# FFN gate/up duo rebuilt with a seeded PSUM bank and reordered weight stream, and piecewise reload of the residual before the last down projection

A Trainium2 kernel in Tile, reviewed for correctness before it was run.

## The reference

~~~python
import math
import jax, jax.numpy as jnp
from jax import lax
import numpy as np
D_MODEL = 2048
BATCH = 1
SEQ = 256
DEPTH = 2
N_A_LAYERS = DEPTH // 2
N_B_LAYERS = DEPTH - N_A_LAYERS
GLA_HEADS = 4
GLA_DK = D_MODEL // 2
GLA_DV = D_MODEL
GLA_HK = GLA_DK // GLA_HEADS
GLA_HV = GLA_DV // GLA_HEADS
GATE_RANK = 16
GATE_TAU = 16.0
GLA_CHUNK = 64
GLA_IN = 2 * GLA_DK + 2 * GLA_DV + GATE_RANK
DIFF_HEADS = 8
DIFF_HD = D_MODEL // DIFF_HEADS // 2
Q_BLOCK = 128
LAMBDA_INIT_STD = 0.1
REL_BUCKETS = 32
REL_MAX_EXACT = REL_BUCKETS // 2
REL_MAX_DIST = 128
D_FF = ((8 * D_MODEL // 3 + 255) // 256) * 256
EPS = 1e-6
kernel_name = "yoco_gla_diffattn_hybrid"
def rmsnorm(x, g):
    xf = x.astype(jnp.float32)
    y = xf * lax.rsqrt(jnp.mean(xf * xf, axis=-1, keepdims=True) + EPS)
    return (y * g.astype(jnp.float32)).astype(x.dtype)
def swiglu(h, w_gate_up, w_down):
    gate, up = jnp.split(h @ w_gate_up, 2, axis=-1)
    return (jax.nn.silu(gate) * up) @ w_down
def _to_chunks(t, n_heads, head_dim):
    b, s, _ = t.shape
    return t.reshape(b, s // GLA_CHUNK, GLA_CHUNK, n_heads, head_dim).transpose(0, 3, 1, 2, 4)
def gla_mixer(h, w_in, w_fgate, b_fgate, g_norm, w_out):
    b, s, _ = h.shape
    f32 = jnp.float32
    proj = h @ w_in
    q, k, v, r, g_lr = jnp.split(
        proj, [GLA_DK, 2 * GLA_DK, 2 * GLA_DK + GLA_DV, 2 * GLA_DK + 2 * GLA_DV], axis=-1)
    log_a = jax.nn.log_sigmoid((g_lr @ w_fgate + b_fgate).astype(f32)) / GATE_TAU
    q = _to_chunks(q.astype(f32), GLA_HEADS, GLA_HK) * (GLA_HK ** -0.5)
    k = _to_chunks(k.astype(f32), GLA_HEADS, GLA_HK)
    v = _to_chunks(v.astype(f32), GLA_HEADS, GLA_HV)
    bcum = jnp.cumsum(_to_chunks(log_a, GLA_HEADS, GLA_HK), axis=-2)
    b_last = bcum[..., -1:, :]
    q_dec = q * jnp.exp(bcum)
    k_inv = k * jnp.exp(-bcum)
    k_end = k * jnp.exp(b_last - bcum)
    causal = jnp.tril(jnp.ones((GLA_CHUNK, GLA_CHUNK), dtype=bool))
    att = jnp.where(causal, jnp.einsum('bhncd,bhnjd->bhncj', q_dec, k_inv), 0.0)
    o_intra = jnp.einsum('bhncj,bhnje->bhnce', att, v)
    def step(state, xs):
        qd, ke, vc, dec = xs
        o = jnp.einsum('bhcd,bhde->bhce', qd, state)
        state = dec[..., None] * state + jnp.einsum('bhcd,bhce->bhde', ke, vc)
        return state, o
    xs = (jnp.moveaxis(q_dec, 2, 0), jnp.moveaxis(k_end, 2, 0), jnp.moveaxis(v, 2, 0),
          jnp.moveaxis(jnp.exp(b_last[..., 0, :]), 2, 0))
    state0 = jnp.zeros((b, GLA_HEADS, GLA_HK, GLA_HV), f32)
    _, o_inter = lax.scan(step, state0, xs)
    o = o_intra + jnp.moveaxis(o_inter, 0, 2)
    o = o.transpose(0, 2, 3, 1, 4).reshape(b, s, GLA_HEADS, GLA_HV)
    gate = jax.nn.silu(r.astype(f32)).reshape(b, s, GLA_HEADS, GLA_HV)
    o = rmsnorm(o, g_norm) * gate
    return o.reshape(b, s, GLA_DV).astype(h.dtype) @ w_out
def t5_bucket(dist):
    n = jnp.maximum(dist, 0)
    nf = jnp.maximum(n, 1).astype(jnp.float32)
    large = REL_MAX_EXACT + (jnp.log(nf / REL_MAX_EXACT) / math.log(REL_MAX_DIST / REL_MAX_EXACT)
                             * (REL_BUCKETS - REL_MAX_EXACT)).astype(jnp.int32)
    large = jnp.minimum(large, REL_BUCKETS - 1)
    return jnp.where(n < REL_MAX_EXACT, n, large)
def shared_kv(x, kv_norm_g, w_kv):
    b, s, _ = x.shape
    k, v = jnp.split(rmsnorm(x, kv_norm_g) @ w_kv, 2, axis=-1)
    k = k.astype(jnp.float32).reshape(b, s, DIFF_HEADS, 2, DIFF_HD).transpose(0, 2, 3, 1, 4)
    v = v.astype(jnp.float32).reshape(b, s, DIFF_HEADS, 2 * DIFF_HD).transpose(0, 2, 1, 3)
    return k, v
def diff_mixer(h, k_sh, v_sh, rel_bias_table, w_q, lam_q1, lam_k1, lam_q2, lam_k2,
               subln_g, w_out, lambda_init):
    b, s, _ = h.shape
    f32 = jnp.float32
    q = (h @ w_q).astype(f32).reshape(b, s, DIFF_HEADS, 2, DIFF_HD) * (DIFF_HD ** -0.5)
    n_blk = s // Q_BLOCK
    q_blocks = q.reshape(b, n_blk, Q_BLOCK, DIFF_HEADS, 2, DIFF_HD).transpose(1, 0, 3, 4, 2, 5)
    lam = (jnp.exp(jnp.sum(lam_q1.astype(f32) * lam_k1.astype(f32)))
           - jnp.exp(jnp.sum(lam_q2.astype(f32) * lam_k2.astype(f32))) + lambda_init)
    table = rel_bias_table.astype(f32)
    k_pos = jnp.arange(s)
    def attend(args):
        qb, start = args
        scores = jnp.einsum('bhmqd,bhmkd->bhmqk', qb, k_sh)
        dist = (start + jnp.arange(Q_BLOCK))[:, None] - k_pos[None, :]
        bias = jnp.take(table, t5_bucket(dist), axis=0)
        scores = scores + jnp.transpose(bias, (2, 0, 1))[None, :, None]
        scores = jnp.where(dist >= 0, scores, -jnp.inf)
        p = jax.nn.softmax(scores, axis=-1)
        a = p[:, :, 0] - lam * p[:, :, 1]
        return jnp.einsum('bhqk,bhke->bhqe', a, v_sh)
    o = lax.map(attend, (q_blocks, jnp.arange(n_blk) * Q_BLOCK))
    o = o.transpose(1, 0, 3, 2, 4).reshape(b, s, DIFF_HEADS, 2 * DIFF_HD)
    o = rmsnorm(o, subln_g) * (1.0 - lambda_init)
    return o.reshape(b, s, D_MODEL).astype(h.dtype) @ w_out
def setup_inputs(seed: int = 0) -> dict:
    key = jax.random.key(seed)
    ks = jax.random.split(key, 24)
    f32 = jnp.float32
    def nrm(k, shape, scale):
        return jax.random.normal(k, shape, f32) * scale
    def gain(k, shape):
        return 1.0 + 0.05 * jax.random.normal(k, shape, f32)
    return {
        "x": nrm(ks[0], (BATCH, SEQ, D_MODEL), 1.0),
        "rel_bias_table": nrm(ks[1], (REL_BUCKETS, DIFF_HEADS), 0.5),
        "kv_norm_g": gain(ks[2], (D_MODEL,)),
        "w_kv": nrm(ks[3], (D_MODEL, 2 * D_MODEL), D_MODEL ** -0.5),
        "gla_w_in": nrm(ks[4], (N_A_LAYERS, D_MODEL, GLA_IN), D_MODEL ** -0.5),
        "gla_w_fgate": nrm(ks[5], (N_A_LAYERS, GATE_RANK, GLA_DK), GATE_RANK ** -0.5),
        "gla_b_fgate": nrm(ks[6], (N_A_LAYERS, GLA_DK), 0.1),
        "gla_norm_g": gain(ks[7], (N_A_LAYERS, GLA_HV)),
        "gla_w_out": nrm(ks[8], (N_A_LAYERS, GLA_DV, D_MODEL), GLA_DV ** -0.5),
        "diff_w_q": nrm(ks[9], (N_B_LAYERS, D_MODEL, D_MODEL), D_MODEL ** -0.5),
        "diff_lam_q1": nrm(ks[10], (N_B_LAYERS, DIFF_HD), LAMBDA_INIT_STD),
        "diff_lam_k1": nrm(ks[11], (N_B_LAYERS, DIFF_HD), LAMBDA_INIT_STD),
        "diff_lam_q2": nrm(ks[12], (N_B_LAYERS, DIFF_HD), LAMBDA_INIT_STD),
        "diff_lam_k2": nrm(ks[13], (N_B_LAYERS, DIFF_HD), LAMBDA_INIT_STD),
        "diff_subln_g": gain(ks[14], (N_B_LAYERS, 2 * DIFF_HD)),
        "diff_w_out": nrm(ks[15], (N_B_LAYERS, D_MODEL, D_MODEL), D_MODEL ** -0.5),
        "pre_mix_g": gain(ks[16], (DEPTH, D_MODEL)),
        "post_mix_g": gain(ks[17], (DEPTH, D_MODEL)),
        "pre_ffn_g": gain(ks[18], (DEPTH, D_MODEL)),
        "post_ffn_g": gain(ks[19], (DEPTH, D_MODEL)),
        "ffn_w_gate_up": nrm(ks[20], (DEPTH, D_MODEL, 2 * D_FF), D_MODEL ** -0.5),
        "ffn_w_down": nrm(ks[21], (DEPTH, D_FF, D_MODEL), D_FF ** -0.5),
    }
def reference(x, rel_bias_table, kv_norm_g, w_kv, gla_w_in, gla_w_fgate, gla_b_fgate,
              gla_norm_g, gla_w_out, diff_w_q, diff_lam_q1, diff_lam_k1, diff_lam_q2,
              diff_lam_k2, diff_subln_g, diff_w_out, pre_mix_g, post_mix_g, pre_ffn_g,
              post_ffn_g, ffn_w_gate_up, ffn_w_down):
    k_sh = None
    v_sh = None
    for i in range(DEPTH):
        h = rmsnorm(x, pre_mix_g[i])
        if i < N_A_LAYERS:
            mix = gla_mixer(h, gla_w_in[i], gla_w_fgate[i], gla_b_fgate[i],
                            gla_norm_g[i], gla_w_out[i])
        else:
            if i == N_A_LAYERS:
                k_sh, v_sh = shared_kv(x, kv_norm_g, w_kv)
            j = i - N_A_LAYERS
            lambda_init = 0.8 - 0.6 * math.exp(-0.3 * i)
            mix = diff_mixer(h, k_sh, v_sh, rel_bias_table, diff_w_q[j], diff_lam_q1[j],
                             diff_lam_k1[j], diff_lam_q2[j], diff_lam_k2[j], diff_subln_g[j],
                             diff_w_out[j], lambda_init)
        x = x + rmsnorm(mix, post_mix_g[i])
        f = swiglu(rmsnorm(x, pre_ffn_g[i]), ffn_w_gate_up[i], ffn_w_down[i])
        x = x + rmsnorm(f, post_ffn_g[i])
    return x
_drawn_inputs = setup_inputs
def setup_inputs(seed=0):
    import zlib
    import numpy as np
    out = dict(_drawn_inputs(seed))
    spreads = {}
    factors = {}
    for name, (base, spread) in spreads.items():
        noise = np.random.default_rng([zlib.crc32(name.encode()), seed]).standard_normal(out[name].shape)
        drawn = base * np.exp(spread * noise) if base else spread * noise
        out[name] = __import__('jax').numpy.asarray(drawn.astype(out[name].dtype))
    for name, factor in factors.items():
        out[name] = (out[name] * factor).astype(out[name].dtype)
    return out
~~~

## The kernel before

This version passed the check below.

Parts that the change does not touch are left out, as marked.

~~~python
import math
from contextlib import ExitStack, contextmanager
import numpy as np
import concourse.bass as bass
import concourse.tile as tile
from concourse import mybir
from concourse._compat import with_exitstack
from concourse.masks import make_identity
F32 = mybir.dt.float32
F32R = mybir.dt.float32r
U8 = mybir.dt.uint8
AF = mybir.ActivationFunctionType
ALU = mybir.AluOpType
AX = mybir.AxisListType
P = 128
D = 2048
SEQ = 256
KT = D // P
C = 512
D_FF = 5632
GLA_HEADS = 4
GLA_DK = 1024
GATE_RANK = 16
RANKS = 3 * GATE_RANK
GATE_TAU = 16.0
CHUNK = 64
DIFF_HEADS = 8
DIFF_HD = 128
REL_BUCKETS = 32
REL_MAX_EXACT = 16
REL_MAX_DIST = 128
EPS = 1e-6
NEG = -1.0e30
LAMBDA_INIT = 0.8 - 0.6 * math.exp(-0.3 * 1)
FF_GROUPS = ((0, 1), (2, 3), (4, 5), (6, 7), (8,), (9, 10))
FAST_MIX = (0, 2, 4, 6)
FAST_FFN = (0, 2, 3, 4, 5, 6)
FAST_SECOND = (0, 2, 4, 6)
FAST_OUT = (0, 2, 3, 5)
FAST_V = (0, 2, 4, 5)
SKEW, LAST_SKEW = 7, 8
CHAIN = (3, 4, 5, 6)
FIRST_X = {1: [(1, 0), (0, 1)], 3: [(1, 1)], 5: [(0, 2)], 7: [(1, 2)], 9: [(0, 3)], 11: [(1, 3)]}
NRAW, NRING = 5, 9
EARLY_BEHIND, LATE_BEHIND, DOWN_BEHIND, GATE_BEHIND = 3, 3, 0, 0
NEW_SUMS = ('w_g',)
V_BEGIN, V_EVERY, V_Q = 16, 3, 1
def ffn_pairs(c):
    return FAST_SECOND if c == 1 else FAST_FFN
def ffn_steps():
    steps, waiting = [], []
    for grp in FF_GROUPS:
        for n, c in enumerate(grp):
            steps.append(("up", c))
            if waiting and (n or len(grp) > 1):
                steps.append(waiting.pop(0))
        if len(grp) == 1:
            steps.append(waiting.pop(0))
            waiting.append(("down", grp, (0, 1, 2, 3)))
        else:
            steps.append(("down", grp, (0, 1)))
            waiting.append(("down", grp, (2, 3)))
    return steps + waiting
def down_order(grp, chunks):
    if len(grp) == 2 and chunks == (0, 1):
        return [(c, half + s) for half in (0, 2) for c in chunks for s in range(2)]
    return [(c, s) for c in chunks for s in range(2 * len(grp))]
def weight_stream():
    out = []
    def chunk(name, n, ns=8, s0=0):
        out.extend((name, (n, s0 + s), "plain") for s in range(ns))
    def block(name, n):
        out.extend((name, (n, s), "plain") for s in range(2))
    def duo(c1, c2, fast):
        for s in range(8):
            if s in fast:
                out.extend(("duo", (c1, c2, s), kind) for kind in ("a", "b", "c", "d"))
            else:
                out.extend((name, (n, s), "plain") for name, n in (c1, c2))
    def ffn(i):
        for kind, which, *chunks in ffn_steps():
            if kind == "down":
                out.extend((f"w_d{i}", (c, 2 * which[0] + s), "plain") for c, s in down_order(which, *chunks))
            elif which == 0:
                chunk(f"w_gu{i}", 0)
                chunk(f"w_gu{i}", 11)
            else:
                duo((f"w_gu{i}", which), (f"w_gu{i}", 11 + which), ffn_pairs(which))
    chunk("gla_w_r", 0)
    out.append(("gla_w_lr", (0, 0), "beside"))
    for h in range(GLA_HEADS):
        for name in ("gla_w_k", "gla_w_q"):
# ... lines 93 to 95 left out
    for h in range(1, GLA_HEADS):
        duo(("gla_w_v", h), ("gla_w_r", h), FAST_MIX)
    def middle_duo(name, fast):
        chunk(name, 0)
        duo((name, 1), (name, 2), fast)
        chunk(name, 3)
    middle_duo("gla_w_out", FAST_OUT)
    ffn(0)
    chunk("w_v", 0)
    chunk("w_v", 3)
    duo(("w_v", 1), ("w_v", 2), FAST_V)
    for name in ("w_k", "diff_w_q"):
        for n in range(KT):
            block(name, n)
    middle_duo("diff_w_out", FAST_OUT)
    ffn(1)
    return out
def load_list(stream):
    out = []
    for name, idx, kind in stream:
        if kind in ("plain", "beside"):
            out.append((name, idx))
        elif kind == "a":
            out.extend((name, (n, idx[2])) for name, n in idx[:2])
    return out
class Split:
    def __init__(self, tiles):
        self.tiles = tiles
    def part(self, kt, n, sl, which):
        tile, k = self.tiles[kt // 8], kt % 8
        return tile[:, k : k + n, which, sl]
    def hi(self, kt, sl=slice(None)):
        return self.part(kt, 1, sl, 0)[:, 0, :]
    def lo(self, kt, sl=slice(None)):
        return self.part(kt, 1, sl, 1)[:, 0, :]
    def tokens(self, kt, b):
        sl = slice(b * P, (b + 1) * P)
        return self.hi(kt, sl), self.lo(kt, sl)
    def both(self, kt):
        return self.tiles[kt // 8][:, kt % 8, :, :].rearrange("p w t -> p (w t)")
class Forms:
    def __init__(self, pairs, always, tile):
        self.pairs, self.tiles, self.d = pairs, [tile], None
        self.plain = [k for k in range(KT) if k // 2 not in always]
    def all(self, i, p):
        return self.tiles[i // 4][:, i % 4, p, :, :]
    def fast(self, i, which):
        return tuple(self.all(i, p)[:, which, :] for p in range(2))
    def diff(self, kt):
        return tuple(self.d[:, self.plain.index(kt), p, :] for p in range(2))
class Trunk:
    def __init__(self, ctx, tc, t):
        self.ctx, self.tc, self.nc, self.t = ctx, tc, tc.nc, t
        def pool(name, **kw):
            return ctx.enter_context(tc.tile_pool(name=name, bufs=1, **kw))
# ... lines 151 to 169 left out
        self.ident = self.const.tile([P, P], F32, tag="ident", name="ident")
# ... lines 171 to 173 left out
    def acc(self):
        return self.psum.tile([P, C], F32, tag="acc", name=self.uid("acc"), bufs=6)
    def tp(self):
        return self.psum.tile([P, 4, P], F32, tag="tp", name=self.uid("tp"), bufs=2)
    def scratch(self):
        return self.hs.tile([P, C], F32, tag="hs", name=self.uid("hs"), bufs=3)
    def stat(self, w=4):
        return self.const.tile([P, w], F32, tag=f"stat{w}", name=self.uid("st"), bufs=8)
    def keep(self, name, w=1):
        return self.const.tile([P, w], F32, tag=name, name=name)
    def whole(self, i, shape, name, dt=F32):
        return self.big.tile(shape, dt, tag=f"big{i}", name=name)
    def pair(self, i, what):
        return Split([self.whole(2 * i + j, [P, KT // 2, 2, SEQ], f"{what}_{j}", F32R) for j in range(2)])
    def urgent(self, fn):
        def run(*a):
            with self.tc.high_priority():
                fn(*a)
        return run
    def defer(self, ticks, fn):
        self.later.append([ticks, fn])
    def tick(self):
        for e in self.later:
            e[0] -= 1
# ... lines 198 to 201 left out
    def load(self):
        name, idx = self.loads[self.n_dma]
        raw = self.ring.tile([P, 1024], F32, tag="raw", name=self.uid("raw"), bufs=NRAW)
# ... lines 205 to 212 left out
    def places(self, w):
        if w == 1024:
            return [self.ring.tile([P, w], F32R, tag=n, name=self.uid(n), bufs=NRING) for n in ("hi", "lo")]
# ... lines 216 to 220 left out
        return [pool.tile([P, w], F32R, tag=n + "5", name=self.uid(n), bufs=bufs) for n in ("hi", "lo")]
    def split_halves(self, src):
        nc = self.nc
        hi, lo = self.places(2 * C)
# ... lines 225 to 228 left out
        return hi, lo
    def split(self, src, gp=False):
        nc = self.nc
        w = src.shape[-1]
# ... lines 233 to 239 left out
        return hi, lo
    def split_beside(self, src):
        hi = self.places(1024)[0]
        self.nc.scalar.copy(hi, src)
# ... lines 244 to 249 left out
    def sums(self):
        nc = self.nc
        r1, r2 = self.pending
        t2 = self.narrow[0].tile([P, C], F32, tag="sum", name=self.uid("sum"))
# ... lines 254 to 262 left out
    def convert_ffn(self, kind):
# ... lines 264 to 266 left out
        if kind == "b":
            r1, r2 = self.pending
            t1 = self.narrow[0].tile([P, C], F32, tag="sum", name=self.uid("sum"))
# ... lines 270 to 296 left out
    def pump(self):
        n = len(self.stream)
        while self.n_conv < min(n, self.n_free + NRING, self.n_take + self.cap):
            self.convert()
            while self.n_dma < min(len(self.loads), self.n_done + NRAW):
                self.load()
    def take(self, name, idx, kind="plain"):
        n = self.n_take
        assert self.stream[n] == (name, idx, kind), (self.stream[n], name, idx, kind)
# ... lines 306 to 308 left out
    @contextmanager
    def behind(self, ahead):
        made = [n for n in self.parts if n < self.n_take + ahead]
        if not made or not ahead:
# ... lines 313 to 315 left out
        with self.tc.issue_after(cast), self.tc.issue_after(rest):
            yield
    def free(self):
        self.n_free += 1
        self.cap += self.n_free >= 8
        self.pump()
    def mm_act(self, ps, aT, b, s, wp, ns, onto=False):
        nc = self.nc
        whi, wlo = wp
# ... lines 325 to 333 left out
    def chunk_act(self, aT, w, n, ns, evac, s0=0, head=0, tail=0, hook=None):
# ... lines 335 to 348 left out
        for s in range(head, ns - tail):
            wp = self.take(w, (n, s0 + s))
            for b in range(2):
# ... lines 352 to 356 left out
                if b:
                    self.free()
                self.tick()
        if not tail:
            return
        for s in range(ns - tail, ns):
            subs[s] = self.take(w, (n, s0 + s))
            self.mm_act(ps[0], aT, 0, s, subs[s], ns)
            self.tick()
        evac(0, ps[0])
        for s in range(ns - tail, ns):
            self.mm_act(ps[1], aT, 1, s, subs[s], ns)
            self.free()
            self.tick()
        evac(1, ps[1])
    def down_act(self, aT, w, s0, order, ns, evac, skew=0, base=None):
        ps, taken = {}, {}
        def run(u, b):
            c, s = order[u]
            if c not in ps:
                ps[c] = [self.acc(), self.acc()]
                if base:
                    for i in range(2):
                        self.nc.scalar.copy(ps[c][i], base(c, i))
            if not b:
                taken[u] = self.take(w, (c, s0 + s))
            self.mm_act(ps[c][b], aT, b, s, taken[u], ns, base is not None)
            if s == ns - 1:
                evac(c, b, ps[c][b])
            if b:
                self.free()
            self.tick()
        n = len(order) - skew
        for u in range(n):
            run(u, 0)
            run(u, 1)
        for b in range(2):
            for u in range(n, len(order)):
                run(u, b)
    def triple(self, ps, a, w, j, first, last):
        nc = self.nc
        ah, al = a
        wh, wl = (t[:, j * C : (j + 1) * C] for t in w)
        nc.tensor.matmul(ps, ah, wh, start=first, stop=False)
        nc.tensor.matmul(ps, ah, wl, start=False, stop=False)
        nc.tensor.matmul(ps, al, wh, start=False, stop=last)
    def duo_act(self, aT, forms, fast, c1, c2, early, late):
        ps = [self.acc() for _ in range(6)] + [self.tp().rearrange("p j t -> p (j t)")]
        for s in range(8):
            k1, k2 = 2 * s, 2 * s + 1
            if s in fast:
                f = forms.pairs.index(s)
                plan = {
                    "a": ((0, (k1, 0)), (1, (k2, 0))),
                    "b": ((6, (f, 2)), (2, (f, 3))),
                    "c": ((4, (f, 0)), (3, (k2, 1))),
                    "d": ((5, (f, 1)),),
                }
                first, last = s == fast[0], s == fast[-1]
                for kind, prods in plan.items():
                    wp = self.take("duo", (c1, c2, s), kind)
                    for j, (bank, (i, which)) in enumerate(prods):
                        plain = kind == "a" or bank == 3
                        a = aT.tokens(i, which) if plain else forms.fast(i, which)
                        stop = last and bank in (0, 5, 6)
                        self.triple(ps[bank], a, wp, j, first, stop)
                    self.free()
                    if kind != "d":
                        self.tick()
                if last:
                    with self.behind(EARLY_BEHIND):
                        early(ps)
                continue
            for (w, n), pair in ((c1, ((1, 0), (3, 1))), (c2, ((4, 1), (2, 2)))):
                wp = self.take(w, (n, s))
                for bank, which in pair:
                    for j in range(2):
                        a = forms.diff(k1 + j) if which == 2 else aT.tokens(k1 + j, which)
                        self.triple(ps[bank], a, wp, j, False, s == 7 and j == 1)
                    if s == 7:
                        with self.behind(LATE_BEHIND):
                            late(bank, ps)
                    if bank in (2, 3):
                        self.free()
                    self.tick()
    def duo_apart(self, aT, forms, fast, chunks, early, late):
        ps = {}
        def add(bank, a, wp, j, last):
            first = bank not in ps
            if first:
# ... lines 447 to 491 left out
    def build_forms(self, aT, forms, rooms):
        nc = self.nc
        def op(out, in0, in1, how):
            nc.vector.tensor_tensor(out=out, in0=in0, in1=in1, op=how)
        def split(dst, src):
            hi, lo = dst
            nc.scalar.copy(hi, src)
# ... lines 499 to 539 left out
    def summed(self, out, p=P):
# ... lines 541 to 544 left out
        return evac
    def split_T(self, dst, kt0, src, b):
        nc = self.nc
        tp = self.tp()
# ... lines 549 to 569 left out
    def square(self, src, acc):
        junk = self.hs.tile([P, C], F32, tag="junk", name=self.uid("junk"), bufs=1)
        self.nc.scalar.activation(junk[:, : src.shape[-1]], src, AF.Square, accum_out=acc)
    def gain(self, vec, c):
        g = self.hs.tile([P, C], F32, tag="gain", name=self.uid("gain"), bufs=2)
# ... lines 575 to 577 left out
    def past(self, ins):
# ... lines 579 to 581 left out
        with self.tc.issue_after(ins):
            yield
    def scaled_T(self, dst, b, c, xc, gi, plain=None):
        nc = self.nc
        tp = self.tp()
# ... lines 587 to 611 left out
    def row_rstd(self, rs, name):
# ... lines 613 to 618 left out
        r = self.const.tile([P, SEQ], F32, tag="row_rstd", name=name)
# ... lines 620 to 634 left out
    def setup(self):
# ... lines 636 to 638 left out
        self.gcols = const.tile([P, 5 * KT], F32, tag="gcols", name="gcols")
# ... lines 640 to 654 left out
        self.ones = const.tile([P, P], F32, tag="ones", name="ones")
# ... lines 656 to 658 left out
        mh = const.tile([P, 1], F32, tag="mhalf", name="mhalf")
        nc.gpsimd.memset(mh, -0.5)
        self.mhalf = mh
        self.scan_mask = const.tile([P, C], F32, tag="scan_mask", name="scan_mask")
# ... lines 663 to 668 left out
        self.tri = const.tile([P, P], U8, tag="tri8", name="tri8")
        nc.vector.tensor_copy(self.tri, tri)
    def setup_diff(self):
        nc, t = self.nc, self.t
        const = self.const
        lv = const.tile([P, 4, P], F32, tag="scan_mask", name="lam_vecs")
        for i, name in enumerate(("q1", "k1", "q2", "k2")):
            nc.sync.dma_start(lv[:, i, :], t["diff_lam_" + name].partition_broadcast(P))
        st = const.tile([P, 8], F32, tag="lamst", name="lam_st")
# ... lines 678 to 687 left out
        tab = const.tile([REL_BUCKETS + 1, DIFF_HEADS], F32, tag="tab", name="tab")
# ... lines 689 to 694 left out
        self.bias_dram = self.dram.tile([DIFF_HEADS, P, 384], F32, tag="bias", name="bias_dram")
        vec = self.dram.tile([DIFF_HEADS, 384], F32, tag="bias_vec", name="bias_vec")
# ... lines 697 to 700 left out
        self.subg = const.tile([P, SEQ], F32, tag="subg", name="subg")
# ... lines 702 to 721 left out
    def gla_decays_2(self, e, decs, h, t1, t2):
# ... lines 723 to 734 left out
        decs[h] = self.const.tile([P, 8], F32, tag="dec", name=f"dec{h}", bufs=2)
# ... lines 736 to 797 left out
    def gla(self, gp, hT, rs):
        nc, t = self.nc, self.t
        self.bf = gp.tile([P, 8], F32, tag="bf", name="bf")
        gn = gp.tile([P, C], F32, tag="gnorm", name="gnorm")
# ... lines 802 to 805 left out
        def r_chunk(hook):
            sr = s5[:, :2, :]
            def gated(b, ps):
                nc.scalar.activation(sr[:, b, :], ps, AF.Silu, scale=rs[b])
                nc.vector.tensor_tensor(out=sr[:, b, :], in0=sr[:, b, :], in1=gn, op=ALU.mult)
# ... lines 811 to 849 left out
        ats = [gp.tile([P, 3, P], F32, tag=f"at{h}", name=f"at{h}") for h in range(GLA_HEADS)]
# ... lines 851 to 920 left out
        return oT
    def gla_duo(self, hT, forms, h, s5, v, gn, rs):
        nc = self.nc
        sr = s5[:, 2 * (h % 2) : 2 * (h % 2) + 2, :]
        made = []
        def op(out, in0, in1, how):
            nc.vector.tensor_tensor(out=out, in0=in0, in1=in1, op=how)
        def early(ps):
            made.extend((self.scratch(), self.scratch()))
            w, x = made
            nc.scalar.copy(v[:, 0, :], ps[0])
            op(w, ps[5], v[:, 0, :], ALU.subtract)
            op(x, ps[6], w, ALU.subtract)
        def gated(b, src):
            nc.scalar.activation(sr[:, b, :], src, AF.Silu, scale=rs[b])
            self.defer(1, lambda: op(sr[:, b, :], sr[:, b, :], gn, ALU.mult))
        def late(bank, ps):
            w, x = made
            if bank == 1:
# ... lines 940 to 952 left out
        return sr
    def proj_out(self, aT, w, post, after, name, i, narrow, begin, reload_at, reload):
        nc = self.nc
        ss = [self.stat(), self.stat()]
# ... lines 957 to 960 left out
        def op(out, in0, in1, how):
            nc.vector.tensor_tensor(out=out, in0=in0, in1=in1, op=how)
        def part(b, c):
            if not f:
                f.append(self.whole(5, [P, 2, D], name))
# ... lines 966 to 974 left out
        def evac(c):
            def run(b, ps):
                op(part(b, c), ps, gains[c], ALU.mult)
                self.square(ps, ss[b][:, c : c + 1])
                if c == 3:
                    after(b, self.add_norm([part(b, i) for i in range(4)], b, ss[b]))
            return run
        self.defer(begin, form_steps)
        self.defer(reload_at, reload)
        self.defer(8, lambda: next_gain(1))
        self.chunk_act(aT, w, 0, 8, evac(0))
        self.defer(6, lambda: next_gain(2))
        made = []
        def early(ps):
            made.extend((self.scratch(), self.scratch()))
            v, y = made
            p1, x = part(0, 1), part(1, 1)
            nc.scalar.copy(p1, ps[0])
            op(v, ps[5], p1, ALU.subtract)
            op(x, ps[6], v, ALU.subtract)
            op(y, ps[4], x, ALU.subtract)
            op(v, ps[4], v, ALU.add)
        def late(bank, ps):
            b, c = {1: (0, 1), 3: (1, 1), 2: (0, 2), 7: (1, 2)}[bank]
            fc = part(b, c)
            op(fc, ps[bank], fc if c == 1 else made[b], ALU.add)
            self.square(fc, ss[b][:, c : c + 1])
            op(fc, fc, gains[c], ALU.mult)
        self.duo_apart(aT, forms, FAST_OUT, ((w, 1), (w, 2)), early, late)
        self.defer(5, lambda: next_gain(3))
        self.chunk_act(aT, w, 3, 8, self.urgent(evac(3)), tail=SKEW)
    def gated_duo(self, hT, forms, w, c, rs, new_sg):
        nc = self.nc
        made = []
        def op(out, in0, in1, how):
            nc.vector.tensor_tensor(out=out, in0=in0, in1=in1, op=how)
        def gated(b, up):
            sg = made[0]
            nc.vector.scalar_tensor_tensor(
                out=sg[:, b, :], in0=up, scalar=rs[b], in1=sg[:, b, :], op0=ALU.mult, op1=ALU.mult
            )
        def early(ps):
            made.extend((new_sg(), self.scratch(), self.scratch()))
            sg, v, y = made
            nc.scalar.copy(sg[:, 0, :], ps[0])
            op(v, ps[5], sg[:, 0, :], ALU.subtract)
            op(sg[:, 1, :], ps[6], v, ALU.subtract)
            op(y, ps[4], sg[:, 1, :], ALU.subtract)
            op(v, ps[4], v, ALU.add)
        def late(bank, ps):
            sg, v, y = made
            if bank in (1, 3):
                b = bank // 2
                op(sg[:, b, :], ps[bank], sg[:, b, :], ALU.add)
                nc.scalar.activation(sg[:, b, :], sg[:, b, :], AF.Silu, scale=rs[b])
            else:
                b, part = (0, v) if bank == 2 else (1, y)
                op(part, ps[bank], part, ALU.add)
                gated(b, part)
        self.duo_apart(hT, forms, ffn_pairs(c), ((w, c), (w, 11 + c)), early, late)
        return made[0]
    def ffn(self, fp, hT, rs, gi, wgu, wd, post, after, name, reload, side=None):
        nc = self.nc
        self.narrow, self.n_narrow = (fp, 2, 2), 0
        forms = Forms(FAST_FFN, range(8), self.whole(4, [P, 4, 2, 4, P], f"{name}_fast", F32R))
        self.rest_of(forms, 2 * gi + 1, f"{name}_rest")
        temp = self.whole(5, [P, 4, C], f"{name}_temp")
        rooms = [(temp[:, 2 * (i % 2), :], temp[:, 2 * (i % 2) + 1, :]) for i in range(len(FAST_FFN) + 1)]
        steps = sum(self.build_forms(hT, forms, rooms), [])
        ss = [self.stat(), self.stat()]
        gTs, gains = {}, {}
        first, last = FF_GROUPS[0], FF_GROUPS[-1]
        def gate_T(sg, c):
            grp = next(g for g in FF_GROUPS if c in g)
            if c == grp[0]:
                gTs[grp] = Split([self.whole(2 * gi, [P, KT // 2, 2, SEQ], f"{name}_gT{c}", F32R)])
            for b in range(2):
                with self.behind(GATE_BEHIND):
                    self.split_T(gTs[grp], 4 * grp.index(c), sg[:, b, :], b)
        def new_sg():
            return fp.tile([P, 2, C], F32, tag="sg", name=self.uid("sg"))
        def gated_first():
            sg = new_sg()
            def evac_gate(b, ps):
                nc.scalar.activation(sg[:, b, :], ps, AF.Silu, scale=rs[b])
            def evac_up(b, ps):
                nc.vector.scalar_tensor_tensor(
                    out=sg[:, b, :], in0=ps, scalar=rs[b], in1=sg[:, b, :], op0=ALU.mult, op1=ALU.mult
                )
            self.chunk_act(hT, wgu, 0, 8, evac_gate, head=SKEW)
            for j, step in enumerate(steps):
                self.defer(2 * j + 1, step)
            self.chunk_act(hT, wgu, 11, 8, evac_up)
            return sg
        def evac(grp, c, b, ps):
            fc = part(c, b)
            if grp != last:
                nc.scalar.copy(fc, ps)
                return
            self.square(ps, ss[b][:, c : c + 1])
            nc.vector.tensor_tensor(out=fc, in0=ps, in1=gains[c], op=ALU.mult)
            if c == 3:
                after(b, self.add_norm([part(i, b) for i in range(4)], b, ss[b]))
        def part(c, b):
            return f[0][:, b, c * C : (c + 1) * C]
        f = []
        plan = ffn_steps()
        for n, (kind, which, *chunks) in enumerate(plan):
            if kind == "up":
                sg = self.gated_duo(hT, forms, wgu, which, rs, new_sg) if which else gated_first()
                follow = plan[n + 1]
                wait = 4
                if follow[0] == "down" and which not in follow[1]:
                    wait = 2 * len(down_order(*follow[1:])) + 1
                self.defer(wait, lambda sg=sg, c=which: gate_T(sg, c))
                continue
            chunks, skew = chunks[0], 0
            if not f:
                f.append(self.whole(5, [P, 2, D], name))
                if side:
                    self.defer(5, side)
            if which == last:
                if chunks[0] == 0:
                    reload()
                else:
                    skew = LAST_SKEW
                for c in chunks:
                    gains[c] = self.gain(post, c)
            def done(c, b, ps, grp=which):
                if skew:
                    self.urgent(evac)(grp, c, b, ps)
                else:
                    with self.behind(DOWN_BEHIND):
                        evac(grp, c, b, ps)
            base = None if which == first else part
            self.down_act(gTs[which], wd, 2 * which[0], down_order(which, chunks), 2 * len(which), done, skew, base)
    def values(self, vp, aT, rs, i, steps, every):
        nc = self.nc
        v = self.whole(5, [P, 2, D], "v_sh")
        forms = Forms(FAST_V, range(8), None)
        self.narrow, self.n_narrow = (vp, 3, 0), 0
        def part(b, c):
            return v[:, b, c * C : (c + 1) * C]
        def op(out, in0, in1, how):
            nc.vector.tensor_tensor(out=out, in0=in0, in1=in1, op=how)
        def form_steps():
            forms.tiles = [self.whole(i, [P, 4, 2, 4, P], "v_fast", F32R)]
            rooms = [(part(0, 1 + n % 2), part(1, 1 + n % 2)) for n in range(5)]
            for n, step in enumerate(self.build_forms(aT, forms, rooms)[0]):
                self.defer(1 + V_EVERY * n, step)
        def evac(c):
            def run(b, ps):
                nc.scalar.activation(part(b, c), ps, AF.Identity, scale=rs[b])
            return run
        self.defer(V_BEGIN, form_steps)
        self.chunk_act(aT, "w_v", 0, 8, evac(0), head=SKEW)
        made = []
        def early(ps):
            made.extend((self.scratch(), self.scratch()))
            u, y = made
# ... lines 1135 to 1139 left out
            op(u, ps[4], u, ALU.add)
        def late(bank, ps):
            b, c = {1: (0, 1), 3: (1, 1), 2: (0, 2), 7: (1, 2)}[bank]
            vc = part(b, c)
# ... lines 1144 to 1152 left out
    def diff_stages(self, dp, oT, q, kT, v, h):
        nc = self.nc
        ctx = {}
        bias = dp.tile([P, SEQ], F32, tag="bias", name=f"bias{h}")
        src = self.bias_dram[h]
        nc.sync.dma_start(bias, bass.AP(tensor=src.tensor, offset=src.offset + 127, ap=[[383, P], [1, SEQ]]))
        def scores():
            ctx["s"] = []
            for b in range(2):
# ... lines 1162 to 1168 left out
                s = dp.tile([P, 2, n], F32, tag=f"s{b}", name=f"s{h}_{b}")
# ... lines 1170 to 1189 left out
        def a_T():
# ... lines 1191 to 1194 left out
            ctx["aT"] = dp.tile([P, 3, P], F32, tag="aT", name=f"aT{h}")
            nc.scalar.copy(ctx["aT"], tpa[:, :3, :])
        def att_v():
            ctx["o"] = []
            for b in range(2):
# ... lines 1200 to 1206 left out
                self.square(o[:, :SEQ], ss[:, 0:1])
                ctx["o"].append((o, ss))
        def normed():
            ctx["og"] = []
            for b, (o, ss) in enumerate(ctx["o"]):
                og = self.scratch()[:, :SEQ]
                nc.vector.scalar_tensor_tensor(
                    out=og, in0=o[:, :SEQ], scalar=self.rstd(ss, SEQ, 1), in1=self.subg, op0=ALU.mult, op1=ALU.mult
                )
                ctx["og"].append(og)
        def out_T():
            tpo = self.tp()
            for b in range(2):
                for j in range(2):
                    nc.tensor.transpose(tpo[:, 2 * j + b, :], ctx["og"][b][:, j * P : (j + 1) * P], self.ident)
            hi, lo = (oT.part(2 * h, 2, slice(None), i) for i in range(2))
            tpo2 = tpo.rearrange("p (j b) t -> p j (b t)", j=2)
            nc.scalar.copy(hi, tpo2)
            nc.vector.tensor_tensor(out=lo, in0=tpo2, in1=hi.bitcast(F32), op=ALU.subtract)
        for subs, fn in ((3, scores), (6, combine), (9, a_T), (11, att_v), (13, normed), (14, out_T)):
            self.defer(subs, self.urgent(fn) if h == DIFF_HEADS - 1 else fn)
    def norm_to(self, dst, gi, rs, name, plain=None):
        def after(b, xs):
            xc = []
            ss = self.stat()
            for c in range(4):
                self.defer(1 + c // 2, self.urgent(lambda: xc.append(next(xs))))
                self.defer(CHAIN[c], self.urgent(lambda c=c: self.scaled_T(dst, b, c, xc[c], gi, plain)))
                self.defer(11 + c // 2, lambda c=c: self.x_square(ss, b, c))
            self.defer(13, lambda: rs.append(self.rstd(ss, D, 4, self.keep(f"{name}{b}"))))
        return after
    def run(self):
        nc, tc, t = self.nc, self.tc, self.t
        self.setup()
        self.pool_lo.update((3, 5))
        hT = self.pair(0, "h_mix0")
        rs = []
        def reload(src, name):
            self.x = self.whole(4, [P, 2, D], name)
            for b in range(2):
                nc.sync.dma_start(self.x[:, b, :], src[b])
        with tc.tile_pool(name="gla", bufs=1) as gp:
            oT = self.gla(gp, hT, rs)
            rs = []
            x_mix0 = self.dram.tile([2, P, D], F32, tag="x_mix0", name="x_mix0")
            hT = Split([])
            norm = self.norm_to(hT, 1, rs, "rs_ffn0_")
            def stored(b, xs, hT=hT, norm=norm):
                hT.tiles = hT.tiles or self.pair(0, "h_ffn0").tiles
                norm(b, xs)
                self.defer(4, lambda: nc.sync.dma_start(x_mix0[b], self.x[:, b, :]))
            self.proj_out(
                oT, "gla_w_out", t["post_mix_g"][0:1], stored, "f_mix0", 0, (gp, 1, 2), 10, 12,
                lambda: reload(t["x"].rearrange("(b p) d -> b p d", b=2), "x_again"),
            )
        x_dram = self.dram.tile([2, P, D], F32, tag="x_dram", name="x_dram")
        hkv, rs_kv = [], []
        with tc.tile_pool(name="ffn0", bufs=1) as fp:
            def after(b, xs):
                if b == 0:
                    hkv.append(self.pair(0, "h_kv"))
                    self.xT = self.whole(3, [P, KT, SEQ], "x_T")
                    self.norm_kv = self.norm_to(hkv[0], 2, rs_kv, "rs_kv_", self.xT)
                self.norm_kv(b, xs)
                self.defer(4, lambda: nc.sync.dma_start(x_dram[b], self.x[:, b, :]))
            self.ffn(fp, hT, rs, 1, "w_gu0", "w_d0", t["post_ffn_g"][0:1], after, "f_ffn0", lambda: reload(x_mix0, "x_ffn0"), self.setup_diff)
        hq = Split([None, None])
        def q_norm(kt):
            i = kt // 8
            hq.tiles[i] = hq.tiles[i] or self.whole(2 + 2 * i, [P, KT // 2, 2, SEQ], f"h_q{i}", F32R)
            self.scaled(hq, kt, self.xT[:, kt, :], 3)
        q_steps = [lambda kt=(i + 8) % KT: q_norm(kt) for i in range(KT)]
        with tc.tile_pool(name="values", bufs=1) as vp:
            v = self.values(vp, hkv[0], rs_kv, 2, q_steps, 1)
        with tc.tile_pool(name="diff", bufs=1) as dp:
            kT = self.whole(3, [P, KT, SEQ], "k_sh")
            row = self.row_rstd(rs_kv, "row_rstd_kv")
            for i in range(KT // 2):
                for j in range(2):
                    self.block_w(hkv[0], "w_k", 2 * i + j, self.summed(kT[:, 2 * i + j, :]))
                    if j == 0:
                        self.tick()
                kp = kT[:, 2 * i : 2 * i + 2, :]
                nc.vector.tensor_tensor(
                    out=kp, in0=kp, in1=row[:, None, :].to_broadcast([P, 2, SEQ]), op=ALU.mult
                )
                self.tick()
            oT = self.pair(0, "diff_oT")
            for h in range(DIFF_HEADS):
                q = dp.tile([P, 2, SEQ], F32, tag="q", name=f"q{h}", bufs=2)
                for j in range(2):
                    self.block_w(hq, "diff_w_q", 2 * h + j, self.summed(q[:, j, :]))
                    if j == 0:
                        self.tick()
                nc.vector.scalar_tensor_tensor(
                    out=q, in0=q, scalar=DIFF_HD ** -0.5,
                    in1=row[:, None, :].to_broadcast([P, 2, SEQ]), op0=ALU.mult, op1=ALU.mult,
                )
                self.diff_stages(dp, oT, q, kT, v, h)
                self.tick()
            hT = Split([])
            rs = []
            x_mix1 = self.dram.tile([2, P, D], F32, tag="x_mix1", name="x_mix1")
            norm = self.norm_to(hT, 4, rs, "rs_ffn1_")
            def stored(b, xs):
                hT.tiles = hT.tiles or self.pair(1, "h_ffn1").tiles
                norm(b, xs)
                self.defer(4, lambda: nc.sync.dma_start(x_mix1[b], self.x[:, b, :]))
            self.proj_out(
                oT, "diff_w_out", t["post_mix_g"][1:2], stored, "f_mix1", 2, (dp, 1, 2), 13, 32,
                lambda: reload(x_dram, "x_mid"),
            )
        with tc.tile_pool(name="ffn1", bufs=1) as fp:
            def store(b, xs):
                for c, xc in enumerate(xs):
                    nc.sync.dma_start(t["out"][b * P : (b + 1) * P, c * C : (c + 1) * C], xc)
            self.ffn(fp, hT, rs, 0, "w_gu1", "w_d1", t["post_ffn_g"][1:2], store, "f_ffn1", lambda: reload(x_mix1, "x_ffn1"))
@with_exitstack
def yoco_trunk(ctx: ExitStack, tc: tile.TileContext, tensors):
    Trunk(ctx, tc, tensors).run()
def _act(w):
    k, n = w.shape
    return w.reshape(k // 256, 2, P, n // C, C).transpose(3, 0, 2, 1, 4).reshape(n // C, k // 256, P, 1024)
def _wst(w):
    k, n = w.shape
    return w.reshape(2, 8, P, n // P, P).transpose(3, 0, 2, 1, 4).reshape(n // P, 2, P, 1024)
def _onehot():
    dist = 255 - np.arange(384)
    n = np.maximum(dist, 1).astype(np.float32)
    large = REL_MAX_EXACT + (
        np.log(n / REL_MAX_EXACT) / math.log(REL_MAX_DIST / REL_MAX_EXACT) * (REL_BUCKETS - REL_MAX_EXACT)
    ).astype(np.int32)
# ... lines 1339 to 1341 left out
def _layout(inp):
    a = {k: np.asarray(v) for k, v in inp.items()}
    wi = a["gla_w_in"][0]
    ranks = wi[:, 6144:6160]
# ... lines 1346 to 1385 left out
def kernel(**inputs):
# ... lines 1387 to 1391 left out
    for name, a in _layout(inputs).items():
        a = np.ascontiguousarray(a)
        arrays[f"in_{name}_dram"] = a
        tensors[name] = nc.dram_tensor(
            f"in_{name}_dram", a.shape, mybir.dt.from_np(a.dtype), kind="ExternalInput"
        ).ap()
    tensors["out"] = nc.dram_tensor("out_0_dram", (SEQ, D), F32, kind="ExternalOutput").ap()
# ... lines 1399 to 1403 left out
~~~

## The change

The seven-product duo of the FFN gets its own routine, `duo_seeded`. It postpones the plain up-projection products until the fast products have been combined, writes the partial result for the second token block straight into a PSUM bank, and lets the remaining matmuls accumulate on top. This saves a scratch tile and one vector addition per chunk and lets the combination run earlier, at high priority. The weight stream is reordered to match, the first transposition of gated values moves to the first tick, and the residual is reloaded in eight spaced DMAs instead of two.

~~~diff
--- before.py
+++ after.py
@@ -40,10 +40,11 @@
 FAST_V = (0, 2, 4, 5)
 SKEW, LAST_SKEW = 7, 8
 CHAIN = (3, 4, 5, 6)
 FIRST_X = {1: [(1, 0), (0, 1)], 3: [(1, 1)], 5: [(0, 2)], 7: [(1, 2)], 9: [(0, 3)], 11: [(1, 3)]}
+RELOAD_BEGIN, RELOAD_EVERY = 4, 3
 NRAW, NRING = 5, 9
-EARLY_BEHIND, LATE_BEHIND, DOWN_BEHIND, GATE_BEHIND = 3, 3, 0, 0
+EARLY_BEHIND, LATE_BEHIND, DOWN_BEHIND, GATE_BEHIND = 1, 3, 0, 0
 NEW_SUMS = ('w_g',)
 V_BEGIN, V_EVERY, V_Q = 16, 3, 1
 def ffn_pairs(c):
     return FAST_SECOND if c == 1 else FAST_FFN
@@ -71,9 +72,16 @@
         out.extend((name, (n, s0 + s), "plain") for s in range(ns))
     def block(name, n):
         out.extend((name, (n, s), "plain") for s in range(2))
     def duo(c1, c2, fast):
+        apart = c1[0][:4] == "w_gu"
+        kept = [s for s in range(7) if s not in fast] if apart else []
         for s in range(8):
+            if s == 7:
+                out.extend((c2[0], (c2[1], s), "plain") for s in kept)
+            if s in kept:
+                out.append((c1[0], (c1[1], s), "plain"))
+                continue
             if s in fast:
                 out.extend(("duo", (c1, c2, s), kind) for kind in ("a", "b", "c", "d"))
             else:
                 out.extend((name, (n, s), "plain") for name, n in (c1, c2))
@@ -392,15 +400,74 @@
             run(u, 1)
         for b in range(2):
             for u in range(n, len(order)):
                 run(u, b)
-    def triple(self, ps, a, w, j, first, last):
+    def duo_seeded(self, aT, forms, fast, chunks, early, late):
+        ps, held = {}, []
+        (w1, n1), (w2, n2) = chunks
+        def bank_of(bank):
+            if bank not in ps:
+                ps[bank] = self.tp().rearrange("p j t -> p (j t)") if bank in (2, 6) else self.acc()
+                return True
+            return False
+        def add(bank, a, wp, j, last, onto=False):
+            first = bank_of(bank)
+            self.triple(ps[bank], a, wp, j, first and not onto, last, onto)
+        def plain(bank, s, b, wp, last, onto=False):
+            for j in range(2):
+                add(bank, aT.tokens(2 * s + j, b), wp, j, last and j == 1, onto)
+            if last:
+                with self.behind(LATE_BEHIND):
+                    late(bank, ps)
+            self.tick()
+        for s in range(7):
+            k1, k2 = 2 * s, 2 * s + 1
+            if s not in fast:
+                wp = self.take(w1, (n1, s))
+                for b, bank in enumerate((1, 3)):
+                    plain(bank, s, b, wp, False)
+                self.free()
+                held.append(s)
+                continue
+            f, last = forms.pairs.index(s), s == fast[-1]
+            plan = {
+                "a": ((0, aT.tokens(k1, 0)), (1, aT.tokens(k2, 0))),
+                "b": ((6, forms.fast(f, 2)), (2, forms.fast(f, 3))),
+                "c": ((5, forms.fast(f, 1)), (3, aT.tokens(k2, 1))),
+                "d": ((4, forms.fast(f, 0)),),
+            }
+            for kind, prods in plan.items():
+                wp = self.take("duo", (*chunks, s), kind)
+                for j, (bank, a) in enumerate(prods):
+                    add(bank, a, wp, j, last and bank in (0, 4, 5, 6))
+                self.free()
+                if kind != "d":
+                    self.tick()
+            if last:
+                bank_of(7)
+                with self.behind(EARLY_BEHIND):
+                    self.urgent(early)(ps)
+        kept = [(s, self.take(w2, (n2, s))) for s in held]
+        for s, wp in kept:
+            plain(2, s, 0, wp, False)
+        wp = self.take(w1, (n1, 7))
+        for b, bank in enumerate((1, 3)):
+            plain(bank, 7, b, wp, True)
+        for s, wp2 in kept:
+            plain(7, s, 1, wp2, False, True)
+            self.free()
+        self.free()
+        wp = self.take(w2, (n2, 7))
+        plain(2, 7, 0, wp, True)
+        plain(7, 7, 1, wp, True, True)
+        self.free()
+    def triple(self, ps, a, w, j, first, last, onto=False):
         nc = self.nc
         ah, al = a
         wh, wl = (t[:, j * C : (j + 1) * C] for t in w)
-        nc.tensor.matmul(ps, ah, wh, start=first, stop=False)
-        nc.tensor.matmul(ps, ah, wl, start=False, stop=False)
-        nc.tensor.matmul(ps, al, wh, start=False, stop=last)
+        nc.tensor.matmul(ps, ah, wh, start=first, stop=False, skip_group_check=onto)
+        nc.tensor.matmul(ps, ah, wl, start=False, stop=False, skip_group_check=onto)
+        nc.tensor.matmul(ps, al, wh, start=False, stop=last, skip_group_check=onto)
     def duo_act(self, aT, forms, fast, c1, c2, early, late):
         ps = [self.acc() for _ in range(6)] + [self.tp().rearrange("p j t -> p (j t)")]
         for s in range(8):
             k1, k2 = 2 * s, 2 * s + 1
@@ -1013,26 +1080,27 @@
             nc.vector.scalar_tensor_tensor(
                 out=sg[:, b, :], in0=up, scalar=rs[b], in1=sg[:, b, :], op0=ALU.mult, op1=ALU.mult
             )
         def early(ps):
-            made.extend((new_sg(), self.scratch(), self.scratch()))
-            sg, v, y = made
+            made.extend((new_sg(), self.scratch()))
+            sg, v = made
             nc.scalar.copy(sg[:, 0, :], ps[0])
             op(v, ps[5], sg[:, 0, :], ALU.subtract)
             op(sg[:, 1, :], ps[6], v, ALU.subtract)
-            op(y, ps[4], sg[:, 1, :], ALU.subtract)
+            op(ps[7], ps[4], sg[:, 1, :], ALU.subtract)
             op(v, ps[4], v, ALU.add)
         def late(bank, ps):
-            sg, v, y = made
+            sg, v = made
             if bank in (1, 3):
                 b = bank // 2
                 op(sg[:, b, :], ps[bank], sg[:, b, :], ALU.add)
                 nc.scalar.activation(sg[:, b, :], sg[:, b, :], AF.Silu, scale=rs[b])
+            elif bank == 2:
+                op(v, ps[bank], v, ALU.add)
+                gated(0, v)
             else:
-                b, part = (0, v) if bank == 2 else (1, y)
-                op(part, ps[bank], part, ALU.add)
-                gated(b, part)
-        self.duo_apart(hT, forms, ffn_pairs(c), ((w, c), (w, 11 + c)), early, late)
+                gated(1, ps[bank])
+        self.duo_seeded(hT, forms, ffn_pairs(c), ((w, c), (w, 11 + c)), early, late)
         return made[0]
     def ffn(self, fp, hT, rs, gi, wgu, wd, post, after, name, reload, side=None):
         nc = self.nc
         self.narrow, self.n_narrow = (fp, 2, 2), 0
@@ -1082,9 +1150,9 @@
         for n, (kind, which, *chunks) in enumerate(plan):
             if kind == "up":
                 sg = self.gated_duo(hT, forms, wgu, which, rs, new_sg) if which else gated_first()
                 follow = plan[n + 1]
-                wait = 4
+                wait = 4 if which else 1
                 if follow[0] == "down" and which not in follow[1]:
                     wait = 2 * len(down_order(*follow[1:])) + 1
                 self.defer(wait, lambda sg=sg, c=which: gate_T(sg, c))
                 continue
@@ -1244,8 +1312,13 @@
         def reload(src, name):
             self.x = self.whole(4, [P, 2, D], name)
             for b in range(2):
                 nc.sync.dma_start(self.x[:, b, :], src[b])
+        def reload_by_parts(src, name):
+            self.x = x = self.whole(4, [P, 2, D], name)
+            for n in range(8):
+                b, c = n // 4, slice(n % 4 * C, (n % 4 + 1) * C)
+                self.defer(RELOAD_BEGIN + RELOAD_EVERY * n, lambda b=b, c=c: nc.sync.dma_start(x[:, b, c], src[b][:, c]))
         with tc.tile_pool(name="gla", bufs=1) as gp:
             oT = self.gla(gp, hT, rs)
             rs = []
             x_mix0 = self.dram.tile([2, P, D], F32, tag="x_mix0", name="x_mix0")
@@ -1268,9 +1341,9 @@
                     self.xT = self.whole(3, [P, KT, SEQ], "x_T")
                     self.norm_kv = self.norm_to(hkv[0], 2, rs_kv, "rs_kv_", self.xT)
                 self.norm_kv(b, xs)
                 self.defer(4, lambda: nc.sync.dma_start(x_dram[b], self.x[:, b, :]))
-            self.ffn(fp, hT, rs, 1, "w_gu0", "w_d0", t["post_ffn_g"][0:1], after, "f_ffn0", lambda: reload(x_mix0, "x_ffn0"), self.setup_diff)
+            self.ffn(fp, hT, rs, 1, "w_gu0", "w_d0", t["post_ffn_g"][0:1], after, "f_ffn0", lambda: reload_by_parts(x_mix0, "x_ffn0"), self.setup_diff)
         hq = Split([None, None])
         def q_norm(kt):
             i = kt // 8
             hq.tiles[i] = hq.tiles[i] or self.whole(2 + 2 * i, [P, KT // 2, 2, SEQ], f"h_q{i}", F32R)
@@ -1319,9 +1392,9 @@
         with tc.tile_pool(name="ffn1", bufs=1) as fp:
             def store(b, xs):
                 for c, xc in enumerate(xs):
                     nc.sync.dma_start(t["out"][b * P : (b + 1) * P, c * C : (c + 1) * C], xc)
-            self.ffn(fp, hT, rs, 0, "w_gu1", "w_d1", t["post_ffn_g"][1:2], store, "f_ffn1", lambda: reload(x_mix1, "x_ffn1"))
+            self.ffn(fp, hT, rs, 0, "w_gu1", "w_d1", t["post_ffn_g"][1:2], store, "f_ffn1", lambda: reload_by_parts(x_mix1, "x_ffn1"))
 @with_exitstack
 def yoco_trunk(ctx: ExitStack, tc: tile.TileContext, tensors):
     Trunk(ctx, tc, tensors).run()
 def _act(w):
~~~

## The check

The check is the build for the chip, then a run in the instruction-level simulator with its race detector on. The run must end, and the outputs must be finite and agree with the reference within bounds. The ways it can end:

A. it passes
B. a data race: two accesses to the same memory (SBUF, PSUM or DRAM) that nothing orders, a PSUM bank conflict among them
C. a semaphore race: a wait that different increments can meet, or an increment or clear that is not ordered with a wait and can change what the wait sees
D. deadlock or hang: instructions wait on each other for ever, whether the build finds the cycle, the simulator stops, or the run times out
E. NaN or inf turns up in an output or on the way
F. wrong values: finite, but they differ from the reference by more than the check allows
G. a read of memory that was never written or still holds another tile's data, or an access out of bounds
H. the build refuses the kernel: no space, an operand or instruction that the hardware rules do not allow, or a check of the builder such as low-precision accumulation
I. the chip stops the program with an error

## The review, before the run

**Seeded bank 7 (least trusted).** `op(ps[7], ps[4], sg[:, 1, :], ALU.subtract)` seeds PSUM from VectorE, and the matmuls follow with `start=False`. The Trainium skill's PSUM page says VectorE does not change the written-bits. The add therefore needs bits left set by an earlier matmul in that slot.
- Bank 7 is an `acc` tile. FFN matmuls into `acc` write all 128 partitions × 512 columns, so they leave every bit set.
- Partial-width users in GLA and `diff_stages` come before the `duo_apart` of `proj_out`. That routine combines eight banks (0–7), which fits only as six `acc` plus two `tp`, so all six `acc` slots are restarted.
- `setup_diff` may use a narrow `acc` in the first down step, but that code is hidden. Four down tiles and that one occupy five slots. The next duo starts five tiles before bank 7 needs a slot. Oldest-first, lowest-first and newest-first selection each leave the never-narrow slot for bank 7.
- `down_act` already seeds `acc` banks the same way and passed.

**PSUM slots.**
- `acc`: banks 0, 1, 5, 3, 4, 7 make exactly six. Bank 7 waits only for the previous down step's evacuation, or in chunk 1 for those of `gated_first`.
- `tp`: banks 6 and 2 take both slots from kind "b" on. `sg` has one buffer, so a `gate_T` issued after kind "b" would close a cycle: it needs bank 6's slot, `early` needs the old `sg`, and `gate_T` must read that `sg`.
- `gate_T(0)` now waits 1 tick, so it lands after kind "a" of chunk 1, before any `tp` of the duo.
- For chunks 2, 4, 6, 8, 9 the wait is 2·8+1 = 17. The down step has 16 ticks, so `gate_T` again lands on the first tick of the next duo. Chunks 1, 3, 5, 7, 10 run it inside a down step. No cycle.

**Stream against takes.** For chunk 1, `kept` is [1, 3, 5]; otherwise it is [1]. The stream gives `(c1, s)` in place, then the kept `c2` pieces before 7, then `(c1,7)`, `(c2,7)`. `duo_seeded` takes them in that order. At most four pieces are held, against a ring of nine. The conversions named by `LATE_BEHIND` reuse slots at least nine pieces back, which are already consumed. Frees equal takes.

**Algebra.**
- `c1`, b1 = ps0 − ps5 + ps6 + ps3.
- `c2`, b0 = ps4 + ps5 − ps0 + ps2.
- `c2`, b1 = ps4 − (ps6 − ps5 + ps0) + plain products, which is the seed plus bank 7.
- Plain `c2` products go to bank 2 with b0 tokens and bank 7 with b1 tokens, so no difference form is needed.
- The plan swaps banks 4 and 5 between kinds "c" and "d" relative to `duo_act`. `convert_ffn` keeps `t1` in the sum tile where `sums` keeps `t2`, which fits.

**Order on sg.** `late(3)` turns `sg[:, 1]` into the Silu gate before `gated(1, ps[7])`. Each vector instruction has at most one PSUM tensor input.

**Flags.** All banks but 7 start in s=0. Banks 0, 4, 5, 6 stop at s=6; 1, 3, 2, 7 stop at s=7. Only bank 7 skips the group check.

**Reload.** The parts fire on ticks 4, 7, …, 25. The b=0 parts (through 13) precede `after(0)`, which runs after 23 ticks. The b=1 parts (through 25) precede `after(1)`, after 31. The lambda binds `b` and `c`, and `x` is fixed. Tile orders the first write after the release of the forms in `big4` and orders the reads after the DRAM stores.

**Forms.** Chunk 1 now reaches s=6 after 15 ticks. The build steps run every second tick from before chunk 11's 16 ticks. With about one step per pair they are finished before the duo starts.

**Constants.** `EARLY_BEHIND` of 1 only loosens ordering hints.

Chances: A 86, B 1, C 0.5, D 4, E 0.5, F 4, G 2, H 1.5, I 0.5.
Forecast: A

## The result

The version passed the check. It also gave the right result on a Trainium2 chip.

## Which parts matter

Each of these was run through the same check:

- the change without its part at lines 400 to 1018 (from `nc.tensor.matmul(ps, ah, wh, start=first, stop=False)`) of the kernel before: was refused by the build ("ValueError: too many values to unpack (expected 2) /   line 1102, in gated_duo: self.duo_seeded(hT, forms, ffn_pairs(c), ((w, c), (w, 11 + c)), early, late) /   line 454, in duo_seeded: plain(bank, 7, b, wp, True)")

## Why

The full version passed and was right on a chip. The single run with a part left out stopped in Python. The orderings below therefore rest on the code and were not tested one by one.

**The seeded bank.** `op(ps[7], ps[4], sg[:, 1, :], ALU.subtract)` writes PSUM from VectorE, and the plain products must add to it. Among the things needed are these two.
- No matmul into the bank may start a group. `bank_of(7)` puts the tile in `ps` before `early`, and `add` passes `first and not onto`, so every matmul into bank 7 has `start=False`. With a start flag, the seed would be overwritten and the second token block of the up projection would lose its fast products: finite, wrong values (not run).
- The written-bits of that slot must already be set. The Trainium skill's PSUM page says VectorE neither sets nor clears them. Full-width matmuls used `acc` tiles earlier, and `triple` writes 128 rows by `C` columns. A narrower group started in that slot afterwards would clear the bank's bits again, and some code that might do so is left out. `down_act` also fills an accumulator with `nc.scalar.copy(ps[c][i], base(c, i))` before matmuls, and it was in the passing kernel.

**The transposition slots.** The tag `tp` has two slots, and banks 6 and 2 hold both from kind "b" until `early` and `late(2)` read them. The tag `sg` has one slot.
- `wait = 4 if which else 1` makes `gate_T` of chunk 0 run on the first tick of chunk 1's duo, after kind "a" and before kind "b".
- A wait of 4 counts as follows. Kinds "a", "b" and "c" of s=0 give three ticks, and the first `plain` of s=1 gives the fourth.
- In code order, banks 6 and 2 would then come first, `gate_T` second and `early` third. `gate_T` would wait for a `tp` slot, which is free only after `early` or `late(2)`. `early` would wait for the `sg` slot, which is free only after `gate_T`. That is a deadlock by reading (not run).
- For chunks 2, 4, 6, 8 and 9 the wait is 17 against 16 ticks of the down step, so `gate_T` again falls on the next duo's first tick.

**Stream and takes.** Chunk 1 keeps s = 1, 3, 5; the other chunks keep s = 1. `duo` emits the kept first-matrix pieces in place, then the kept second-matrix pieces, then both pieces of s=7. `duo_seeded` takes them in that order, and `take` asserts it.

**Algebra.** The seed is ps4 − ps6 + ps5 − ps0. The old code added the late products to that value in `y`. Now bank 7 adds them, and bank 2 receives `b=0` tokens for its plain products.

**Reload.** The parts fire on ticks 4 to 25, three apart. The last step has skew 8, so `after(0)` comes after 23 ticks and `after(1)` after 31. The first block's parts end at tick 13 and the second's at 25. A spacing of 4 would put the last part at tick 32, and `store` of the second FFN goes through `xs` after 31, so there the load would follow its reader in code (not run).

**What the left-out run shows.** Without the part from `triple` into `early`, `made` kept three entries while the new `late` unpacks two. The build stopped at `plain(bank, 7, b, wp, True)`. This shows that the two halves belong together. Bank 7's matmuls come later in the code, so the run does not show whether `skip_group_check=onto` is needed.

**Not settled.** Whether `wait = 1`, the reload spacing or `EARLY_BEHIND` of 1 is needed was not run. `build_forms` and `mm_act` are partly left out, and `add_norm` wholly.

## On a chip

The chip run gave the right result, so the seeded accumulation worked there at least in that run. The Trainium skill's PSUM page says written-bits persist between kernels and that VectorE leaves them alone. By the code, full-width matmuls go into `acc` tiles earlier in the same kernel, so the bits under bank 7 need not come from an earlier program.

## The review in hindsight

The forecast was right. Two steps decided it. One was asking which matmuls had set the bits under the seed in bank 7. The other was placing `gate_T` by tick count: after kind "a" and before banks 6 and 2 occupy both `tp` slots. The second step also named the cycle that a later `gate_T` would close, which would explain why `wait = 4 if which else 1` came with the change. The reload count of 13 against 23 and 25 against 31 was likewise done with numbers.

One argument is weaker than it reads. To deal with a possible narrow `acc` in `setup_diff`, the review says that "Oldest-first, lowest-first and newest-first selection each leave the never-narrow slot for bank 7". Neither the slot policy nor such a tile is printed, so this could not be closed by a line. The earlier full-width use and the seeded `down_act` speak for set bits, but a narrow group started after them would clear the bank's bits, so the passing run rather than the review closed this point. The claim that the forms are built in time, "With about one step per pair", is also an estimate over code left out.

## What to carry to other kernels

When a vector engine seeds PSUM for later matmuls, check both that no later matmul in the bank starts a group and that the written-bits under the whole seed are set at that point. The seed itself does not set them, and a group started in that bank after the last full-width matmuls, even a narrow one, clears the bank's bits in the quadrants it writes. When an accumulator moves into a tag with few slots, count the ticks of every deferred task that uses the same tag and look for a cycle with a single-slot tile. When a helper pair shares a list such as `made`, change producer and consumer together: the run with only one of them changed did not build.
